# Two modulated token-mixing layers over 512 main and 256 context tokens

A Trainium2 kernel in Tile, and a series of changes to it. Each change is traced through the code, then its result is given.

The kernel runs two modulated layers over 768 tokens of width 1024, and most matmuls use float32r operands split into a high and a low part. In its start phase the sync queue loads weights and tokens, ScalarE, GpSimdE and VectorE normalise the tokens, TensorE transposes them into PSUM, and `keep_x` copies the result into `raw`. `mod_mm`, `mod_rows` and `mod_cols` compute the modulation scales and shifts, `h_hi` applies them, `h_lo` takes the low part, and `first_mm` accumulates the first projection into the two `acc0` tiles. In this phase PSUM is shared by two `acc` slots in `pacc` and one slot each for `qk`, `tp` and `hp` in `pmisc`. Data dependencies and slot releases order the engines, and `ko` keeps the instruction that it wraps behind the one issued just before it in program order on its engine.

## The inputs

The reference program's inputs, by name, type and shape:

~~~text
x: float32 [1, 512, 1024]
c: float32 [1, 1024]
ctx: float32 [1, 256, 1024]
c_ctx: float32 [1024]
w_mod: float32 [2, 1024, 3072]
b_mod: float32 [2, 3072]
g_pre: float32 [2, 1024]
g_post: float32 [2, 1024]
ab_w_in: float32 [1, 1024, 7184]
ab_b_gate: float32 [1, 16]
ab_conv: float32 [1, 3, 2048]
ab_mnorm: float32 [1, 1024]
ab_pool_w: float32 [1, 4, 256, 256]
ab_pool_scale: float32 [1, 1024]
ab_w_out: float32 [1, 2048, 1024]
c_w_in: float32 [1, 1024, 2560]
c_sink: float32 [1, 16]
c_w_out: float32 [1, 1024, 1024]
~~~

## The kernel

This version passes the check below. Parts that the changes do not touch are left out, as marked.

~~~python
from contextlib import ExitStack
import numpy as np
import concourse.bass as bass
import concourse.tile as tile
from concourse import mybir
from concourse.masks import make_identity
from concourse._compat import with_exitstack
F32 = mybir.dt.float32
F32R = mybir.dt.float32r
AF = mybir.ActivationFunctionType
ALU = mybir.AluOpType
AX = mybir.AxisListType
PSUM = bass.MemoryType.PSUM
DRAM = bass.MemoryType.DRAM
P = 128
D = 1024
KT = D // P
NX = 512
NC = 256
T = NX + NC
NT = T // P
H = 4
DH = 256
NGATE = 16
GATE = 7 * D
EPS = 1e-6
NEG = -1.0e30
NATIVE = 3
WARM = 10
XB = 6
H32G = ()
HIG = ()
LOADS = ('m0 x0 x1 m1 x2 x3 x4 x5 p0 m2', 'm3 p1', 'm4 p2', 'm5 p3', 'm6 g', 'm7 p4', 'p5', 'p6', 'p7')
SPL = (0, 1, 1, 1, 1, 1, 1, 1)
CL = 0
SPE = 'av'
WRING = 3
W1 = 1
FIRST = 3
WMB = 4
SQ = ()
PAUSE = 0
OPAUSE = 0
RATE = 2.2
ORATE = 1.5
ORATE0 = 1.5
OD = 0
SWITCH = 11
TRQ = 4
PRE = 0
NE = 2
WS1 = 3
WR1 = 6
ORD = '00 01 02 03 10 11 12 13 20 21 22 30 23 31 32 33'
EF = 4
TRT = 't'
RP = 2
LAG = 1
EARLY = 0
RG = ''
OGG = 3
OHG = 1
WOHI = 'aa'
SLOT = 6.3
# ... lines 65 to 67 left out
MARK = (3, 0)
SEQ = 'k01 v01 x5 s3 k2 v2 t x4 k5 t v5 t x3 k4 t v4 k3 t v3 t'
WOL = (0, 1, 3, 3)
CUTS = (0, 512, 1024)
JO = (2, 1, 0)
NB = 3
FIN = ((0, 3), (4, 7), (8, 11))
SCALE = 'a'
MARKD = (2, 0)
SN = (1, 1, 1, 1)
SK = 3.0
LEAD = 6.0
YT = 8.0
WB = 4
WSB = 3
GG = (3.0, 1.0, 1.5, 2.0, 2.5)
VK = (8, 8, 8)
HF = 0
C1 = 0
F0 = 2
YS = 1.2
SIDE = 4
WINDOWS = (2, 4, 8, 16)
PAD = 8
GRID_W = 64
AH = 16
KVH = 4
AD = 64
BIG_POS = 60.0
def f32(ap):
    return ap.bitcast(F32)
@with_exitstack
def tile_trunk(ctx: ExitStack, tc: tile.TileContext, x, c, ctx_in, c_ctx, w_mod, b_mod, g_pre, g_post,
# ... lines 101 to 103 left out
    V, S, G, PE, SY = nc.vector, nc.scalar, nc.gpsimd, nc.tensor, nc.sync
# ... lines 105 to 107 left out
    cst = ctx.enter_context(tc.tile_pool(name="cst", bufs=1))
    dram = ctx.enter_context(tc.tile_pool(name="dram", bufs=1, space=DRAM))
    ident = cst.tile([P, P], F32, name="ident")
    make_identity(nc, ident)
    eps_c = cst.tile([P, 1], F32, name="eps_c")
    G.memset(eps_c, EPS)
    mhalf = cst.tile([P, 8], F32, name="mhalf")
    G.memset(mhalf, -0.5)
    one_c = cst.tile([P, 1], F32, name="one_c")
    G.memset(one_c, 1.0)
    warm = cst.tile([P, 1], F32, name="warm")
    S.activation(warm, one_c, AF.Tanh)
    ones = cst.tile([P, P], F32, name="ones")
    G.memset(ones, 1.0)
    def split(src, hi, lo, hi_eng="a", lo_eng=None):
        if hi_eng == "a":
            S.copy(hi, src)
        elif hi_eng == "g":
            G.tensor_copy(hi, src)
        else:
            V.tensor_copy(hi, src)
        (lo_eng or V).tensor_tensor(lo, src, f32(hi), op=ALU.subtract)
    def ko(ins):
        tc.keep_in_program_order(ins)
    def rstd_from(ssq, n, width, pool, name):
        r = pool.tile([P, width], F32, tag="rs_" + name, name="rs_" + name)
        G.tensor_scalar(r, ssq, 1.0 / n, EPS, op0=ALU.mult, op1=ALU.add)
        r2 = pool.tile([P, width], F32, tag="rr_" + name, name="rr_" + name)
        G.tensor_tensor(r2, r, mhalf[:, 0:width], op=ALU.pow)
        return r2
    cv = cst.tile([P, 144], F32, name="cv")
    cs = cst.tile([P, 2, KT], F32, name="cs")
    A = [cst.tile([P, KT, 2], F32, name=f"A{l}") for l in range(2)]
    Bm = [cst.tile([P, KT, 2], F32, name=f"B{l}") for l in range(2)]
    b1 = [cst.tile([P, KT], F32, name=f"b1_{l}") for l in range(2)]
    mn4 = cst.tile([P, KT], F32, name="mn4")
    ps2 = cst.tile([P, KT], F32, name="ps2")
    kcw = cst.tile([P, 48], F32, name="kcw")
    CC, CBM, CGP = 0, (16, 40), (64, 72)
    CPS, CMN, CCV = 80, 88, 96
    def mod_ab(l, kt, sh, sc):
        V.tensor_scalar(A[l][:, kt, :], sc, b1[l][:, kt:kt + 1], cv[:, CGP[l] + kt:CGP[l] + kt + 1],
                        op0=ALU.add, op1=ALU.mult)
        V.tensor_scalar(Bm[l][:, kt, :], sh, cv[:, CBM[l] + kt:CBM[l] + kt + 1], None, op0=ALU.add)
    l0 = ctx.enter_context(ExitStack())
    hp_pool = l0.enter_context(tc.tile_pool(name="hT", bufs=1, reuse_waits="tile"))
    hhi = [hp_pool.tile([P, T], F32R, name=f"hhi{k}") for k in range(KT)]
    hlo = [hp_pool.tile([P, T], F32R, name=f"hlo{k}") for k in range(KT)]
    wp = l0.enter_context(tc.tile_pool(name="wp", bufs=6, reuse_waits="tile"))
    pacc = l0.enter_context(tc.tile_pool(name="pacc", bufs=2, space=PSUM, reuse_waits="tile"))
    pmisc = l0.enter_context(tc.tile_pool(name="pmisc", bufs=1, space=PSUM, reuse_waits="tile"))
    KH = KT // 2
    WG = 256 + NGATE
    def load_q(src, col0, nm, pool=None, lo_eng=None, his=None, los=None, parts=range(4), width=256, pin=False):
        his, los = [] if his is None else his, [] if los is None else los
        for i in parts:
            ws = wp.tile([P, 2, 256], F32, tag="ws", name=f"ws_{nm}{i}", bufs=WSB if width == WG else WS1)
            pl, sfx = (wp, "") if pool is None else (pool, f"{nm}{i}")
            hi = pl.tile([P, 2, width], F32R, tag="whi" + sfx, name=f"whi_{nm}{i}")
            lo = pl.tile([P, 2, width], F32R, tag="wlo" + sfx, name=f"wlo_{nm}{i}")
# ... lines 168 to 176 left out
    def new_acc(nm):
        return pacc.tile([P, 1024], F32, tag="acc", name="acc_" + nm)
    QO, KO, VO, OO, ZO, UO, GO = 0, D, 2 * D, 3 * D, 4 * D, 5 * D, 6 * D
    win = w_in[0]
    OFF = {"q": QO, "k": KO, "v": VO, "o": OO, "z": ZO, "u": UO, "g": GO}
# ... lines 182 to 187 left out
    def split_next():
        ws, hi, lo = later.pop(0)
        ko((G.tensor_copy if SPE[0] == "g" else S.copy)(hi, ws))
        ko((G if SPE[1] == "g" else V).tensor_tensor(lo, ws, f32(hi), op=ALU.subtract))
    def load0(c_, parts, pin=False):
        if c_ < len(chunks0):
            kind, h = chunks0[c_]
            loaded0.setdefault(c_, ([], []))
            load_q(win_c, OFF[kind] + h * DH, f"{kind}{h}", None, None, *loaded0[c_], parts, WG, pin)
            if c_ == 0:
                for i in parts:
                    split(wg[:, 2 * i:2 * i + 2, :], *(w_[i][:, :, 256:WG] for w_ in loaded0[0]))
    def dense_units():
        for c_, (kind, h) in enumerate(chunks0):
# ... lines 202 to 212 left out
            for gi, grp in enumerate(groups):
                if wide and gi == 0:
                    acc = pmisc.tile([P, 1024], F32, tag="qk", name="acc_v04")
# ... lines 216 to 220 left out
                for j, k in units:
# ... lines 222 to 232 left out
                    if (j, k) in (units[-7], units[-5]) and gi == len(groups) - 1:
                        load0(c_ + 1, (2 if (j, k) == units[-7] else 3,))
                    if not by_row or k % 2:
                        yield 0.64 if by_row else 0.96
                held.append((kind, h, grp, acc))
                while kind in "ug" and kind not in evict0 and gi == 1:
                    yield None
                if kind in evict0:
# ... lines 241 to 246 left out
    def run(us):
        owed[0] += us
        while owed[0] > 0:
            d = next(stream0, None)
            if d is None:
                owed[0] = 0.0
                break
            owed[0] -= d
    def upto(kind, h, each=None):
        spent = 0.0
        while (kind, h) not in done0:
            spent += 0.96
            if each and spent > SK:
# ... lines 260 to 264 left out
    with ExitStack() as st0:
        sp = st0.enter_context(tc.tile_pool(name="start", bufs=1, reuse_waits="tile"))
        vr1 = sp.tile([16, P], F32, name="vr1")
        vr2 = sp.tile([P, P], F32, name="vr2")
        SY.dma_start(vr1, vecs[0:16, :])
        wmod0 = []
        def load_mod0(kt):
            halves = []
            for j in range(2):
                wst = sp.tile([P, KH, 2 * P], F32, tag="wmod", name=f"wmod0_{kt}{j}", bufs=2 * WRING)
                n = KH * 2 * P
                ko(SY.dma_start(wst.rearrange("p k c -> p (k c)"), w_mod_0[kt][:, j * n:j * n + n]))
                halves.append(wst)
            wmod0.append(halves)
        xs = {}
        def load_x(t):
            xs[t] = sp.tile([P, D], F32, tag="xs", name=f"xs{t}", bufs=XB)
            ko(SY.dma_start(xs[t], src_tiles[t]))
        SY.dma_start(vr2, vecs[16:144, :])
        wg = sp.tile([P, KT, NGATE], F32, name="wg")
        bgb = cst.tile([P, NGATE], F32, name="bgb")
        def load_gate():
            ko(SY.dma_start(wg, win[:, GATE:GATE + NGATE].rearrange("(k p) c -> p k c", p=P)))
            ko(SY.dma_start(bgb, b_gate[0:1, :].to_broadcast([P, NGATE])))
        pv = pmisc.tile([P, 512], F32, tag="tp", name="pv")
        PE.transpose(pv[:, 0:16], vr1, ident[0:16, 0:16])
        V.tensor_copy(cv[:, 0:16], pv[:, 0:16])
        pw = pmisc.tile([P, 1024], F32, tag="qk", name="pw")
        for _ in range(WARM):
            ko(PE.transpose(pw[:, 0:P], ident, ident))
        th = sp.tile([P, 16], F32, name="th")
        S.activation(th, cv[:, 0:16], AF.Tanh, scale=0.5)
        t1 = sp.tile([P, 16], F32, name="t1c")
        V.scalar_tensor_tensor(t1, th, 1.0, cv[:, 0:16], op0=ALU.add, op1=ALU.mult)
        V.tensor_scalar(cs.rearrange("p w k -> p (w k)"), t1, 0.5, None, op0=ALU.mult)
        c4 = sp.tile([P, KT, P], F32R, name="c4")
        c4f = sp.tile([P, KT, P], F32, name="c4f")
        G.memset(c4f, 0.0)
        chh = sp.tile([P, KT, 2], F32R, name="chh")
# ... lines 304 to 308 left out
        sel = sp.tile([4, 2], F32, name="sel")
        V.tensor_tensor(sel, ident[0:4, 0:2], ident[0:4, 2:4], op=ALU.add)
        acc0 = []
        HALVES = (0, NX), (NX, T)
        def first_mm(kt, i, outs=(0, 1), parts=(0, 1)):
            ww, hx = ((0, hhi), (0, hlo), (1, hhi))[i]
            for o in outs:
                lh = wq0[ww][kt // 2][:, kt % 2, o * P:(o + 1) * P]
                for a, b in (HALVES[w] for w in parts):
                    ko(PE.matmul(acc0[o][:, a:b], lh, hx[kt][:, a:b], start=(kt == 0 and i == 0),
                                 stop=(kt == KT - 1 and i == 1)))
        psms, rsbs, wms, h32s = {}, {}, {}, {}
        def mod_hi(kt, j):
            wmh = sp.tile([P, KH, 2 * P], F32R, tag="wmh", name=f"wmh{kt}{j}", bufs=WMB)
            ko((G.tensor_copy if (kt + j) % 8 in HIG else S.copy)(wmh, wmod0[kt][j]))
            wms[kt, j] = [wmh]
        def mod_lo(kt, j):
            wml = sp.tile([P, KH, 2 * P], F32R, tag="wml", name=f"wml{kt}{j}", bufs=WMB)
            ko(V.tensor_tensor(wml, wmod0[kt][j], f32(wms[kt, j][0]), op=ALU.subtract))
            wms[kt, j].append(wml)
        def mod_mm(kt):
            psm = psms[kt] = pmisc.tile([P, 512], F32, tag=("hp", "tp")[kt % 2], name=f"psm{kt}")
            for j in range(2):
                for k in range(KH):
                    if kt < NATIVE:
                        ko(PE.matmul(psm[0:2, 0:256], cs[:, :, KH * j + k], wmod0[kt][j][:, k, :],
                                     start=(j == 0 and k == 0), stop=(j == 1 and k == KH - 1)))
                        continue
                    for i, ww in enumerate(wms[kt, j]):
                        ko(PE.matmul(psm[:, 0:256], c4[:, KH * j + k, :], ww[:, k, :],
                                     start=(j == 0 and k == 0 and i == 0), stop=(j == 1 and k == KH - 1 and i == 1)))
        def mod_rows(kt):
            rsb = rsbs[kt] = sp.tile([4, 256], F32, tag="rsb", name=f"rsb{kt}", bufs=2)
            nr = 2 if kt < NATIVE else 4
            ko(V.tensor_copy(rsb[0:nr], psms[kt][0:nr, 0:256]))
        def mod_cols(kt):
            nr = 2 if kt < NATIVE else 4
            psm = psms[kt]
            for w in range(2):
                ko(PE.matmul(psm[:, 256 + 2 * w:258 + 2 * w], rsbs[kt][0:nr, w * P:(w + 1) * P], sel[0:nr], start=True,
                             stop=True))
            mod_ab(0, kt, psm[:, 256:258], psm[:, 258:260])
        def norm_x(t):
            junk = sp.tile([P, D], mybir.dt.bfloat16, tag="junk", name=f"junk{t}", bufs=1)
            ssq = sp.tile([P, 1], F32, tag="ssq", name=f"ssq{t}", bufs=3)
            if t in SQ:
                ko(V.scalar_tensor_tensor(junk, xs[t], 1.0, xs[t], op0=ALU.mult, op1=ALU.mult, accum_out=ssq))
            else:
                ko(S.activation(junk, xs[t], AF.Square, accum_out=ssq))
            r = rstd_from(ssq, D, 1, sp, f"x{t}")
            return lambda: ko(V.tensor_scalar(xs[t], xs[t], r, None, op0=ALU.mult))
        def turn_x(t):
            pt = pmisc.tile([P, 1024], F32, tag="qk", name=f"xT{t}") if t % 2 else new_acc(f"xT{t}")
            for kt in range(KT):
                ko(PE.transpose(pt[:, kt * P:(kt + 1) * P], xs[t][:, kt * P:(kt + 1) * P], ident))
            return pt.rearrange("p (k q) -> p k q", q=P)
        def keep_x(t, pt):
            ts_ = slice(t * P, (t + 1) * P)
            ko(S.copy(raw[0][:, :, ts_], pt[:, 0:4, :]))
            ko(V.tensor_copy(raw[1][:, :, ts_], pt[:, 4:8, :]))
        def h_hi(kt, parts=None):
            if kt not in h32s:
                h32s[kt] = sp.tile([P, T], F32, tag="h32", name=f"h32_{kt}", bufs=2)
            h32 = h32s[kt]
            for w, (a, b) in enumerate(HALVES):
                if parts is None or w in parts:
                    rw, sc, bi = raw[kt // 4][:, kt % 4, a:b], A[0][:, kt, w:w + 1], Bm[0][:, kt, w:w + 1]
                    ko(S.activation(h32[:, a:b], rw, AF.Identity, scale=sc, bias=bi))
            a, b = HALVES[parts[0]] if parts else (0, T)
            ko(S.copy(hhi[kt][:, a:b], h32[:, a:b]))
        def h_lo(kt):
            ko(V.tensor_tensor(hlo[kt], h32s[kt], f32(hhi[kt]), op=ALU.subtract))
        raw = [sp.tile([P, 4, T], F32, name=f"raw{b}") for b in range(2)]
        def loads(n):
            return [(a[0], [int(d) for d in a[1:]]) for a in LOADS[n].split()]
        def load_p(p):
            if p < 4:
                load_q(win_c, QO, "q0", None, None, *wq0, (p,), WG, True)
            else:
                load0(0, (p - 4,), True)
        def load_more(n):
            for what, a in loads(n):
                dict(m=load_mod0, x=load_x, g=load_gate, p=load_p)[what](*a)
        def split_mod(kt, js=(0, 1)):
            for j in js if kt < KT else ():
                mod_hi(kt, j)
                mod_lo(kt, j)
        wq0 = [], []
        load_more(0)
        pv2 = pmisc.tile([P, 512], F32, tag="hp", name="pv2")
        PE.transpose(pv2[:, 0:128], vr2, ident)
        V.tensor_copy(cv[:, 16:144], pv2[:, 0:128])
        for l in range(2):
# ... lines 402 to 406 left out
        V.tensor_scalar(kv[:, :, 8:16], kv[:, :, 8:16], 1.0 / 16.0, None, op0=ALU.mult)
        turned, scale = {}, {}
        def squares(*ts):
            for t in ts:
                scale[t] = norm_x(t)
        def turn(*ts, scaled=0):
            for t in ts[scaled:]:
                scale[t]()
            for t in ts:
                turned[t] = turn_x(t)
        mod_mm(0)
        squares(0)
        turn(0)
        squares(1)
        mod_rows(0)
        turn(1)
        mod_cols(0)
        mod_mm(1)
        keep_x(0, turned[0])
        squares(2)
        keep_x(1, turned[1])
        squares(3)
        turn(2, 3)
        mod_rows(1)
        squares(4, 5)
        keep_x(2, turned[2])
        scale[4]()
        keep_x(3, turned[3])
        scale[5]()
        mod_cols(1)
        turn(4, 5, scaled=2)
        mod_mm(2)
        split_next()
        keep_x(4, turned[4])
        keep_x(5, turned[5])
        acc0.extend(new_acc(f"q0{m}") for m in range(2))
        h_hi(0, (0,))
        first_mm(0, 0, parts=(0,))
        h_hi(0, (1,))
        mod_rows(2)
        mod_cols(2)
        h_lo(0)
        for kt in range(KT):
            load_more(kt + 1)
            if kt + 1 == KT:
# ... lines 452 to 454 left out
                break
            two = kt + 2 < KT
            split_mod(kt + 3, (0,))
            if kt == 0:
                first_mm(kt, 0, parts=(1,))
            h_hi(kt + 1)
            if two and kt:
                mod_mm(kt + 2)
                mod_rows(kt + 2)
            h_lo(kt + 1)
            if kt + 3 < KT:
# ... lines 466 to 468 left out
            if two and kt:
                mod_cols(kt + 2)
            if kt + 3 < KT:
                mod_lo(kt + 3, 1)
            first_mm(kt, 2)
            first_mm(kt, 1)
# ... lines 475 to 479 left out
    ggd = [dram.tile([1, D], F32, name=f"ggd{i}") for i in range(3)]
    ysp = [dram.tile([P, T], F32, name=f"ysp{i}") for i in range(16)]
    with ExitStack() as sth:
        hd = sth.enter_context(tc.tile_pool(name="heads", bufs=1, reuse_waits="tile"))
        cvp = sth.enter_context(tc.tile_pool(name="cvp", bufs=2, reuse_waits="tile"))
        def conv_block(acc, ci, dsth, dstl, nm):
            t1 = cvp.tile([P, T], F32, tag="cv1", name="cv1_" + nm, bufs=2)
            S.activation(t1, acc[:, 0:T], AF.Copy, scale=kcw[:, 16 + ci:17 + ci])
            for a, b_ in ((0, NX), (NX, T)):
                V.scalar_tensor_tensor(t1[:, a + 1:b_], acc[:, a:b_ - 1], kcw[:, ci:ci + 1], t1[:, a + 1:b_],
# ... lines 490 to 493 left out
        def qk_tiles(nm, h, m):
            hi = hd.tile([P, T], F32R, tag=f"{nm}h{m}", name=f"{nm}h{h}{m}")
            lo = hd.tile([P, T], F32R, tag=f"{nm}l{m}", name=f"{nm}l{h}{m}")
            return hi, lo
        qk, vt, ot_, zt_ = {}, {}, {}, {}
        def evict_qk(kind, h, m, acc):
            qk[kind, h, m] = qk_tiles(kind, h, m)
            conv_block(acc, (0 if kind == "q" else 8) + 2 * h + m, *qk[kind, h, m], f"{kind}{h}{m}")
        def evict_v(kind, h, tiles, acc):
            if h not in vt:
                vt[h] = [hd.tile([P, NT, DH], F32R, tag=f"v{s_}", name=f"v{s_}{h}", bufs=2) for s_ in "hl"]
# ... lines 505 to 509 left out
        def evict_oz(kind, h, tiles, acc):
            d = ot_ if kind == "o" else zt_
            if h not in d:
                d[h] = at.tile([P, NT, DH], F32, tag=f"{kind}t", name=f"{kind}t{h}", bufs=1)
            n, t0 = len(tiles), tiles[0]
            tv = d[h][:, t0:t0 + n, :]
            S.activation(tv, acc[:, 0:n, :], AF.Tanh, scale=0.5)
            if kind == "z":
                V.scalar_tensor_tensor(tv, tv, 1.0, acc[:, 0:n, :], op0=ALU.add, op1=ALU.mult)
# ... lines 519 to 521 left out
        gp = sth.enter_context(tc.tile_pool(name="gates", bufs=1, reuse_waits="tile"))
        bias_d = gp.tile([P, NT, 2, H], F32, name="bias_d")
        bias_a = gp.tile([P, NT, 2, H], F32, name="bias_a")
        bias_f = gp.tile([P, NT, 2, H], F32, name="bias_f")
        em = gp.tile([P, NT, 2, H], F32, name="em")
        qv = gp.tile([P, NT, 2, H], F32, name="qv")
        msk = [gp.tile([P, P], F32, name=f"msk{d}") for d in range(2)]
# ... lines 529 to 532 left out
        with ExitStack() as stg:
            gt = stg.enter_context(tc.tile_pool(name="gtmp", bufs=1, reuse_waits="tile"))
            tri = [gt.tile([P, P], F32, name=f"tri{d}") for d in range(2)]
# ... lines 536 to 538 left out
            gtok = gt.tile([P, NT, NGATE], F32, name="gtok")
            pads = [gt.tile([P, NT, 2, 64], F32, name=f"pad{w}") for w in range(2)]
# ... lines 541 to 544 left out
            nt_ = gt.tile([P, NT, NGATE], F32, name="nt")
# ... lines 546 to 549 left out
            lf = gt.tile([P, NT, 2, H], F32, name="lf")
            li = gt.tile([P, NT, 2, H], F32, name="li")
# ... lines 552 to 555 left out
            mrow = [gt.tile([H, T], F32, name=f"mrow{d}") for d in range(2)]
            run(GG[0])
            for t0, t1 in ((4, 6), (0, 4)):
                rows = pmisc.tile([P, 1024], F32, tag="qk", name=f"tg{t0}")
# ... lines 560 to 564 left out
                lrow = gt.tile([P, 512], F32, tag="lrow", name=f"lrow{t0}", bufs=1)
# ... lines 566 to 574 left out
            pc = pmisc.tile([P, 512], F32, tag="hp", name="pc")
# ... lines 576 to 578 left out
            pcs = gt.tile([P, 3, 3, 2, 2, H], F32, name="pcs")
            V.tensor_copy(pcs.rearrange("p i c e d h -> p (i c e d h)"), pc[:, 0:3 * W8])
            b = gt.tile([P, 3, 2, 2, H], F32, name="bcum")
            tot = gt.tile([P, 3, 2, H], F32, name="tot")
# ... lines 583 to 588 left out
            pm = pmisc.tile([P, 512], F32, tag="hp", name="pm")
# ... lines 590 to 594 left out
            mc = gt.tile([P, NT, 2, H], F32, name="mc")
# ... lines 596 to 611 left out
            pq_ = pmisc.tile([P, 512], F32, tag="hp", name="pq_")
            run(GG[3])
            ko(PE.transpose(pq_[0:W8, 0:P], qv.rearrange("p t d h -> p (t d h)"), ident))
            qrow = gt.tile([W8, P], F32, name="qrow")
            V.tensor_copy(qrow, pq_[0:W8, 0:P])
            qdr = dram.tile([NT, 2, H, P], F32, name="qdr")
            SY.dma_start(qdr.rearrange("t d h s -> (t d h) s"), qrow)
        at = sth.enter_context(tc.tile_pool(name="attn", bufs=2, reuse_waits="tile"))
        ssqh = gp.tile([P, NT], F32, name="ssqh")
        mp = sth.enter_context(tc.tile_pool(name="mp", bufs=2, reuse_waits="tile"))
        csb = mp.tile([P, 2, D], F32, name="csb", bufs=1)
        SY.dma_start(csb[:, 0, :], c[0:1, :].to_broadcast([P, D]))
        SY.dma_start(csb[:, 1, :], c_ctx.unsqueeze(0).to_broadcast([P, D]))
        for i in range(4):
            w_, hs_ = i // 2, slice((i % 2) * 512, (i % 2) * 512 + 512)
            cth = mp.tile([P, 512], F32, tag="mjk", name=f"cth{i}", bufs=1)
# ... lines 628 to 630 left out
        md = mp.tile([P, 2, KT, 2, 2], F32, name="md", bufs=1)
        def mods1(kt, ops):
            def item(which, hf):
                wst = mp.tile([P, 512], F32, tag="wmt", name=f"wmt{kt}{which}{hf}", bufs=WB)
                r0 = which * D + kt * P
                SY.dma_start(wst, w_mod_t[r0:r0 + P, hf * 512:hf * 512 + 512])
                for w_ in range(2):
                    yield
                    jk = mp.tile([P, 512], F32, tag="mjk", name=f"mjk{kt}{which}{w_}{hf}", bufs=1)
# ... lines 640 to 645 left out
        def gate_half(l, w, n, ops):
# ... lines 647 to 649 left out
            def item(k):
                wst = mp.tile([P, 512], F32, tag="wmt", name=f"wmg{nm}{k}", bufs=WB)
                SY.dma_start(wst, w_mod[l][k * P:(k + 1) * P, cols])
                yield
                if k == 0:
                    acc.append(mp.tile([P, 512], F32, tag="macc", name="macc" + nm, bufs=1))
# ... lines 656 to 658 left out
            def last():
                gpb = mp.tile([P, 512], F32, tag="wmt", name=f"gpb{nm}", bufs=WB)
# ... lines 661 to 663 left out
                pg_ = pmisc.tile([P, 512], F32, tag="hp", name=f"pgm{nm}")
# ... lines 665 to 668 left out
        GH = [(0, 0, 0), (0, 0, 1), (0, 1, 0), (0, 1, 1), (1, 0, 0), (1, 0, 1)]
# ... lines 670 to 674 left out
        def side_work():
            while side and len(begun) < WB - 1:
                begun.append(side.pop(0))
                next(begun[-1])
            if begun and next(begun[0], 0) == 0:
                begun.pop(0)
        upto("k", 0)
        for h in range(H):
            qb = at.tile([P, 2, T], F32, tag="qb", name=f"qb{h}", bufs=1)
# ... lines 684 to 686 left out
            hs = at.tile([P, NT, DH], F32, tag="hs", name=f"hs{h}", bufs=1)
            order = (4, 5, 0, 1, 2, 3)
            es, rows, turned = {}, {}, {}
            def decays(t):
                isx = t < 4
                ts_ = slice(t * P, (t + 1) * P)
                ef = at.tile([P, T], F32, tag="ef", name=f"ef{h}{t}")
                eb = at.tile([P, T], F32, tag="eb", name=f"eb{h}{t}")
# ... lines 695 to 715 left out
            def scores(t):
# ... lines 717 to 719 left out
                pq = pmisc.tile([P, 1024], F32, tag="qk", name=f"pq{h}{t}")
                den = at.tile([P, 4], F32, tag="den", name=f"den{h}{t}")
# ... lines 722 to 740 left out
                rd = at.tile([P, 2], F32, tag="rd", name=f"rd{h}{t}")
# ... lines 742 to 752 left out
            def turn(t, part):
                if t not in turned:
                    turned[t] = (at.tile([P, NT, P], F32R, tag="sh", name=f"sh{h}{t}"),
                                 at.tile([P, NT, P], F32R, tag="sl", name=f"sl{h}{t}"))
                sh, sl = turned[t]
                g = ((0, 1, 2), (3, 4, 5))[part] if t < 4 else (4, 5)
                n = len(g)
                tp = pmisc.tile([P, 512], F32, tag="tp", name=f"stp{h}{t}{g[0]}")
                for j, s in enumerate(g):
                    ko(PE.transpose(tp[:, j * P:(j + 1) * P], rows[t][:, s * P:(s + 1) * P], ident))
                tv = tp[:, 0:n * P].rearrange("p (s q) -> p s q", q=P)
                split(tv, sh[:, g[0]:g[0] + n, :], sl[:, g[0]:g[0] + n, :])
            def values(t):
# ... lines 766 to 768 left out
                ph = pmisc.tile([P, 512], F32, tag="hp", name=f"ph{h}{t}")
# ... lines 770 to 775 left out
            def side_n(i):
                for _ in range(SN[i]):
                    side_work()
# ... lines 779 to 813 left out
            for m in range(2):
                yt = cvp.tile([P, T], F32, tag="cv1", name=f"yt{h}{m}", bufs=2)
                ci = 2 * h + m
                for g0, g1 in ((0, 4), (4, 6)):
                    run(YT if m == 0 and g0 == 0 else YS)
                    tp = pmisc.tile([P, 512], F32, tag="tp", name=f"ytp{h}{m}{g0}")
# ... lines 820 to 827 left out
    with ExitStack() as stp:
        pp = stp.enter_context(tc.tile_pool(name="pool", bufs=2, reuse_waits="tile"))
        ups = []
        W_P = PAD + NX + PAD + NC + PAD
        WU = NX + PAD + NC
        for i in range(2):
            up = pp.tile([P, W_P], F32, name=f"up{i}", bufs=1)
# ... lines 835 to 837 left out
        def pool_consts(g):
            ivt = pp.tile([P, WU], F32, tag="ivt", name=f"ivt{g}", bufs=1)
            SY.dma_start(ivt, inv_cnt[g:g + 1, :].to_broadcast([P, WU]))
            pws = pp.tile([P, 2, DH], F32, tag="pws", name=f"pws{g}", bufs=1)
            SY.dma_start(pws, pool_w[0, g].rearrange("(k p) c -> p k c", p=P))
            pwh = pp.tile([P, 2, DH], F32R, tag="pwh", name=f"pwh{g}")
            pwl = pp.tile([P, 2, DH], F32R, tag="pwl", name=f"pwl{g}")
            split(pws, pwh, pwl)
            cst_g[g] = ivt, pwh, pwl
        def evict_u(kind, g, m, acc):
# ... lines 848 to 851 left out
            for step in range(g + 1):
                nxt = pp.tile([P, W_P], F32, tag=f"win{step % 2}", name=f"win{g}{m}{step}", bufs=1)
# ... lines 854 to 860 left out
            df = pp.tile([P, WU], F32, tag="df", name=f"df{g}{m}", bufs=1)
            V.tensor_tensor(df, cur[:, PAD:PAD + WU], ivt, op=ALU.mult)
            V.tensor_tensor(df, df, up[:, PAD:PAD + WU], op=ALU.subtract)
            dh = pp.tile([P, WU], F32R, tag="dh", name=f"dh{g}{m}", bufs=3)
            dl = pp.tile([P, WU], F32R, tag="dl", name=f"dl{g}{m}", bufs=3)
# ... lines 866 to 869 left out
        def evict_g(kind, g, m, acc):
            z = pp.tile([P, T], F32, tag="zg", name=f"zg{g}{m}")
            a = S.activation(z, acc[:, 0:T], AF.Tanh, scale=0.5)
            b = V.scalar_tensor_tensor(z, z, 1.0, acc[:, 0:T], op0=ALU.add, op1=ALU.mult)
            if (g, m) == MARK:
                marks.update(a=a.ins, b=b.ins)
            zg[g, m] = z
        def mix(g):
            _, pwh, pwl = cst_g[g]
            for m in range(2):
# ... lines 880 to 885 left out
                yt = pp.tile([P, T], F32, tag="ytp", name=f"ytp{g}{m}")
# ... lines 887 to 899 left out
    x1 = [dram.tile([P, D], F32, name=f"x1_{t}") for t in range(4)]
    r1 = ctx.enter_context(ExitStack())
    h1p = r1.enter_context(tc.tile_pool(name="h1p", bufs=1, reuse_waits="tile"))
    h1h = [h1p.tile([P, KT, P], F32R, name=f"h1h{t}") for t in range(4)]
    h1l = [h1p.tile([P, KT, P], F32R, name=f"h1l{t}") for t in range(4)]
    wp = r1.enter_context(tc.tile_pool(name="wp1", bufs=WR1, reuse_waits="tile"))
    r1c = ctx.enter_context(ExitStack())
    wkv = r1c.enter_context(tc.tile_pool(name="wkv", bufs=1, reuse_waits="tile"))
    h1cp = r1c.enter_context(tc.tile_pool(name="h1cp", bufs=1, reuse_waits="tile"))
    h1h += [h1cp.tile([P, KT, P], F32R, name=f"h1h{t}") for t in (4, 5)]
    h1l += [h1cp.tile([P, KT, P], F32R, name=f"h1l{t}") for t in (4, 5)]
    fcs = ctx.enter_context(ExitStack())
    fc = fcs.enter_context(tc.tile_pool(name="fc", bufs=1, reuse_waits="tile"))
    gg = [fc.tile([P, D], F32, name=f"gg{i}") for i in range(2)]
    fx = fcs.enter_context(tc.tile_pool(name="fx", bufs=2, reuse_waits="tile"))
    def finish0(t, acc, pt_pool, pt_tag):
        w_ = 0 if t < 4 else 1
        xr = fx.tile([P, D], F32, tag="xr", name=f"xr{t}")
        SY.dma_start(xr, src_tiles[t])
        junk = fx.tile([P, D], F32, tag="junk", name=f"junko{t}", bufs=1)
        ssq = fx.tile([P, 1], F32, tag="ssq", name=f"ssqo{t}")
# ... lines 921 to 926 left out
        jk = fx.tile([P, D], F32, tag="jk", name=f"jk{t}")
        ssq = fx.tile([P, 1], F32, tag="ssq", name=f"sq{t}")
# ... lines 929 to 935 left out
        for b in range(2):
            hx = fx.tile([P, 4, P], F32, tag=f"hx{b}", name=f"hx{t}{b}", bufs=1)
            tp = pt_pool.tile([P, 512], F32, tag=f"{pt_tag}{b}", name=f"h1t{t}{b}", bufs=1)
# ... lines 939 to 949 left out
    AQ, AK, AV, AZ = 0, D, D + KVH * AD, D + 2 * KVH * AD
    wkk = wvv = None
    with ExitStack() as sto:
        op_ = sto.enter_context(tc.tile_pool(name="op", bufs=2, side="right", reuse_waits="tile"))
        po = sto.enter_context(tc.tile_pool(name="po", bufs=3, space=PSUM, reuse_waits="tile"))
        src, fin = {}, {}
        for gi, tiles in enumerate(((0, 1, 2), (3, 4, 5))):
            ny = len(tiles) * P
            accs = [po.tile([P, D], F32, tag="po", name=f"po{t}") for t in tiles]
            c0 = tiles[0] * P
            for k in range(16):
                with ExitStack() as after:
# ... lines 962 to 964 left out
                    ws = op_.tile([P, D], F32, tag="ows", name=f"ows{gi}{k}", bufs=2)
                    SY.dma_start(ws, w_out[0, k * P:(k + 1) * P, :])
                    ys = op_.tile([P, 384], F32, tag="oys", name=f"oys{gi}{k}")
                    SY.dma_start(ys[:, 0:ny], ysp[k][:, c0:c0 + ny])
                    whi = op_.tile([P, D], F32R, tag="owh", name=f"owh{gi}{k}")
                    wlo = op_.tile([P, D], F32R, tag="owl", name=f"owl{gi}{k}")
                    yhi = op_.tile([P, 384], F32R, tag="oyh", name=f"oyh{gi}{k}")
                    ylo = op_.tile([P, 384], F32R, tag="oyl", name=f"oyl{gi}{k}")
# ... lines 973 to 994 left out
            for j in JO:
                t = tiles[j]
                src[t] = fc.tile([P, D], F32, tag="yv", name=f"yv{t}", bufs=3)
                (S.copy if j % 2 else V.tensor_copy)(src[t], accs[j])
    with ExitStack() as sta:
        ap = sta.enter_context(tc.tile_pool(name="ap", bufs=2, side="right", reuse_waits="tile"))
        psM = sta.enter_context(tc.tile_pool(name="psM", bufs=1, space=PSUM, reuse_waits="tile"))
        psf = sta.enter_context(ExitStack())
        psF = psf.enter_context(tc.tile_pool(name="psF", bufs=1, space=PSUM, reuse_waits="tile"))
        snk = ap.tile([P, AH], F32, name="snk", bufs=1)
        SY.dma_start(snk, c_sink[0:1, :].to_broadcast([P, AH]))
        nsk = ap.tile([P, AH], F32, name="nsk", bufs=1)
        V.tensor_scalar(nsk, snk, -1.0, None, op0=ALU.mult)
        kTh = ap.tile([P, KVH, T], F32R, name="kTh", bufs=1)
        kTl = ap.tile([P, KVH, T], F32R, name="kTl", bufs=1)
        vS = ap.tile([P, NT, KVH, P], F32R, name="vS", bufs=1)
        apr = cosb = sinb = None
        def open_rope():
            nonlocal apr, cosb, sinb
            stk = sta.enter_context(ExitStack())
            apr = stk.enter_context(tc.tile_pool(name="apr", bufs=2, side="right", reuse_waits="tile"))
            cosb = apr.tile([P, 4, AD], F32, name="cosb", bufs=1)
            sinb = apr.tile([P, 4, AD], F32, name="sinb", bufs=1)
# ... lines 1018 to 1021 left out
        def dense1(w, tiles, nm):
# ... lines 1023 to 1025 left out
            acc = psM.tile([P, 512], F32, tag="pv" if third else "acc", name="acc1" + nm, bufs=1 if third else 2)
# ... lines 1027 to 1033 left out
        def rope(src, t, nm):
            sv = src.rearrange("p (h c) -> p h c", c=AD)
            t1 = apr.tile([P, 4, AD], F32, tag="rp1", name="rp1" + nm, bufs=RP)
            t2 = apr.tile([P, 4, AD], F32, tag="rp2", name="rp2" + nm, bufs=1)
# ... lines 1038 to 1043 left out
        def k_part(tiles):
            acc = dense1(wkk, tiles, f"k{tiles[0]}")
            for j, t in enumerate(tiles):
                kr = rope(acc[:, j, :], t, f"k{t}") if t < 4 else acc[:, j, :].rearrange("p (h c) -> p h c", c=AD)
                kk = apr.tile([P, 4, 2, AD], F32, tag="kst", name=f"kk{t}")
                S.copy(kk, kr.unsqueeze(2).to_broadcast([P, 4, 2, AD]))
                turns.append((kk.rearrange("p h w c -> p h (w c)"), t))
        def k_turn():
            kk, t = turns.pop(0)
            tp = psM.tile([P, 512], F32, tag="tp", name=f"trk{t}", bufs=2)
            for hh in range(4):
                ko(PE.transpose(tp[:, hh * P:(hh + 1) * P], kk[:, hh, :], ident))
            ts_ = slice(t * P, (t + 1) * P)
            split(tp.rearrange("p (h q) -> p h q", q=P), kTh[:, :, ts_], kTl[:, :, ts_])
        def v_part(tiles):
            acc = dense1(wvv, tiles, f"v{tiles[0]}")
            t0, t1 = tiles[0], tiles[-1] + 1
            av = acc.rearrange("p t (h c) -> p t h c", c=AD)
            split(av, vS[:, t0:t1, :, 0:AD], vS[:, t0:t1, :, AD:P])
        woh, wol, ya = [], [], {}
        def load_wo(k, pool, stage, ring=4, sb=2):
            hi = pool.tile([P, D], F32R, tag="woh", name=f"woh{k}", bufs=ring)
            lo = pool.tile([P, D], F32R, tag="wol", name=f"wol{k}", bufs=ring)
            for j in range(2):
                sl = slice(j * 512, j * 512 + 512)
                ws = stage.tile([P, 512], F32, tag="ws", name=f"wos{k}{j}", bufs=sb)
# ... lines 1070 to 1095 left out
        psS = sta.enter_context(tc.tile_pool(name="psS", bufs=2, space=PSUM, reuse_waits="tile"))
        psE = sta.enter_context(tc.tile_pool(name="psE", bufs=1, space=PSUM, reuse_waits="tile"))
        r1c.close()
        aprs.close()
        woe = sta.enter_context(tc.tile_pool(name="woe", bufs=1, side="right", reuse_waits="tile"))
        for k in range(NE):
            load_wo(k, woe, wp, NE, WS1)
        apq = sta.enter_context(tc.tile_pool(name="apq", bufs=2, side="right", reuse_waits="tile"))
        ogp = sta.enter_context(tc.tile_pool(name="ogp", bufs=1, side="right", reuse_waits="tile"))
        og = [ogp.tile([P, KT, P], F32, name=f"og{i}") for i in range(4)]
        ap2 = sta.enter_context(tc.tile_pool(name="ap2", bufs=2, side="right", reuse_waits="tile"))
        aprs = open_rope()
        mA = ap2.tile([P, 640], F32, name="mA", bufs=1)
        m0 = ap2.tile([P, 512], F32, name="m0", bufs=1)
# ... lines 1110 to 1114 left out
        def key_tiles(i):
            return [4, 5] + list(range(max(0, i - 1), min(4, i + 2)))
        class Att:
            def __init__(self, g, i):
                self.g, self.i, self.nm = g, i, f"{g}{i}"
                self.keys = key_tiles(i)
                self.n = len(self.keys) * P
                self.mx = ap2.tile([P, 4], F32, tag="mx", name="mx" + self.nm)
                self.den = ap2.tile([P, 4], F32, tag="dn", name="dn" + self.nm)
                self.ps, self.hl, self.pv = [], [], None
            def score(self, hh):
# ... lines 1126 to 1128 left out
                def mm(dst, head, k0, w):
                    lhs = qTs[g][:, head, i * P:(i + 1) * P]
                    for pi, kk in enumerate((kTh, kTl)):
                        ko(PE.matmul(dst, lhs, kk[:, g, k0:k0 + w], start=(pi == 0), stop=(pi == 1)))
                if hh == 0 and n > 512:
                    self.edge = psE.tile([P, 512], F32, tag="E", name="E" + self.nm)
                    for head in range(4):
                        mm(self.edge[:, head * P:(head + 1) * P], head, (b0 + 2) * P, P)
                pS = psS.tile([P, 512], F32, tag="S", name="S" + nm)
                mm(pS[:, 0:256], hh, NX, 256)
                mm(pS[:, 256:512], hh, b0 * P, 256)
                p_ = ap2.tile([P, 640], F32, tag="p", name="p" + nm, bufs=8)
# ... lines 1141 to 1148 left out
                if hh == 3:
                    es = ap2.tile([P, 4], F32, tag="es", name="es" + self.nm)
# ... lines 1151 to 1154 left out
            def turn(self, j):
                tp = psM.tile([P, 512], F32, tag="tp", name=f"pt{self.nm}{j}", bufs=2)
                for hh in range(4):
                    ko(PE.transpose(tp[:, hh * P:(hh + 1) * P], self.ps[hh][:, j * P:(j + 1) * P], ident))
                ph_ = ap2.tile([P, 512], F32R, tag="ph", name=f"ph{self.nm}{j}", bufs=LAG + 1)
                pl_ = ap2.tile([P, 512], F32R, tag="pl", name=f"pl{self.nm}{j}", bufs=LAG + 1)
                split(tp, ph_, pl_)
                self.hl.append((ph_, pl_))
            def values(self, j):
                if j == 0:
                    self.pv = psM.tile([P, 512], F32, tag="pv", name="pv" + self.nm)
                for pi, pp_ in enumerate(self.hl[j]):
                    ko(PE.matmul(self.pv, vS[:, self.keys[j], self.g, :], pp_, start=(j == 0 and pi == 0),
                                 stop=(j == len(self.keys) - 1 and pi == 1)))
            def gate(self):
                gz = ap2.tile([P, 4, AD], F32, tag="gz", name="gz" + self.nm)
                V.scalar_tensor_tensor(gz, zts[self.g][:, self.i, :].rearrange("p (h c) -> p h c", c=AD), 0.5,
                                       self.den.unsqueeze(2).to_broadcast([P, 4, AD]), op0=ALU.mult, op1=ALU.mult)
                tg = psM.tile([P, 512], F32, tag="tp", name="tg" + self.nm, bufs=2)
# ... lines 1174 to 1176 left out
                self.gt = ap2.tile([P, 2, P], F32, tag="gt", name="gt" + self.nm)
                S.copy(self.gt, tg[:, 0:256].rearrange("p (j q) -> p j q", q=P))
            def close(self):
                g, pvv = self.g, self.pv.rearrange("p (j e q) -> p j e q", e=2, q=P)
                ot = ap2.tile([P, 2, P], F32, tag="ot", name="ot" + self.nm)
# ... lines 1182 to 1188 left out
        def load_chunk(c_, parts=range(4)):
            kind, g = chunks[c_]
            loaded.setdefault(c_, ([], []))
            load_q(cwin_c, (AQ if kind == "q" else AZ) + g * 256, f"{kind}{g}", None, G, *loaded[c_], parts)
        pend, efree = [], [True]
        def tr_q(qs, g, t0):
            if TRT == "E":
                tp = psE.tile([P, 512], F32, tag="E", name=f"trq{g}{t0}")
            else:
                tp = psM.tile([P, 512], F32, tag="tp", name=f"trq{g}{t0}", bufs=2)
# ... lines 1199 to 1211 left out
        def projections():
            for c_, t0 in [(c_, t0) for c_ in range(len(chunks)) for t0 in (0, 2)]:
                kind, g = chunks[c_]
                if t0 == 0:
                    if kind == "q":
                        qTs[g] = apq.tile([P, 4, NX], F32R, tag="qT", name=f"qT{g}")
                    else:
                        zts[g] = apq.tile([P, 4, 256], F32, tag="zt", name=f"zt{g}")
                hi, lo = loaded[c_]
                acc = psM.tile([P, 512], F32, tag="acc", name=f"acc1{kind}{g}{t0}", bufs=2).rearrange("p (t c) -> p t c", c=256)
# ... lines 1222 to 1246 left out
        def out_prep(i, b):
            ohl = ohp.tile([P, 2, 4, P], F32R, tag="ohl", name=f"ohl{i}{b}", bufs=2)
            split(og[i][:, 4 * b:4 * b + 4, :], ohl[:, 0], ohl[:, 1], lo_eng=G if b < OHG else V)
            ohls[i, b] = ohl
        def out_part(i, b):
            if b == 0:
                ya[i] = ohp.tile([P, D], F32, tag="ya", name=f"ya{i}", bufs=4)
            else:
                xr1 = wo.tile([P, D], F32, tag="xr1", name=f"xr1_{i}", bufs=2)
                SY.dma_start(xr1, x1[i])
                ss = ohp.tile([P, 4], F32, tag="ss", name=f"ss{i}", bufs=2)
            ohl, yg = ohls[i, b], []
            cuts = CUTS if (i, b) == (3, 1) else (0, 512, D)
            for n, (a, e) in enumerate(zip(cuts, cuts[1:])):
                ns, w = slice(a, e), e - a
                acc = psM.tile([P, 512], F32, tag="acc", name=f"fin{i}{b}{n}", bufs=2)[:, 0:w]
# ... lines 1263 to 1270 left out
                else:
                    V.tensor_tensor(y, acc, y, op=ALU.add)
                    jk = ohp.tile([P, 512], F32, tag="jk", name=f"fjk{i}{n}", bufs=1)
# ... lines 1274 to 1276 left out
                    else:
                        yg.append(ap2.tile([P, 640], F32, tag="p", name=f"yg{i}{n}", bufs=8)[:, 0:w])
# ... lines 1279 to 1291 left out
        def pump():
            while len(prepped) < len(parts):
                p = parts[len(prepped)]
                if p not in ready or len(prepped) - sum(("o",) + q in done for q in parts) >= 2:
                    break
                out_prep(*p)
                prepped.append(p)
# ... lines 1299 to 1306 left out
        def step(gen):
            try:
                next(gen)
                return True
            except StopIteration:
                return False
        proj = projections()
        def need(*keys):
            while not all(k_ in done for k_ in keys):
                if not step(proj):
                    while pend:
                        pend.pop(0)()
# ... lines 1319 to 1336 left out
        for r in range(18):
            if r == SWITCH:
# ... lines 1339 to 1344 left out
                ohp = sta.enter_context(tc.tile_pool(name="ohp", bufs=1, side="right", reuse_waits="tile"))
                wo = sta.enter_context(tc.tile_pool(name="wo", bufs=1, reuse_waits="tile"))
                for k in range(NE, 4):
                    load_wo(k, wo, wo)
                ggx1 = wo.tile([P, D], F32, name="ggx1")
# ... lines 1350 to 1383 left out
_NAMES = ['x', 'c', 'ctx', 'c_ctx', 'w_mod', 'b_mod', 'g_pre', 'g_post', 'ab_w_in', 'ab_b_gate', 'ab_conv',
          'ab_mnorm', 'ab_pool_w', 'ab_pool_scale', 'ab_w_out', 'c_w_in', 'c_sink', 'c_w_out']
def _more(inputs):
    wt = np.ascontiguousarray(np.asarray(inputs['w_mod'])[1, :, 0:2 * D].T)
    wm0 = np.asarray(inputs['w_mod'])[0, :, 0:2 * D].reshape(KT, P, 2, KT, P)
    wm0 = np.ascontiguousarray(wm0.transpose(3, 1, 0, 2, 4)).reshape(KT, P, KT * 2 * P)
    vecs = np.concatenate([np.asarray(inputs[n_]).reshape(-1, P) for n_ in (
        'c', 'c_ctx', 'b_mod', 'g_pre', 'ab_pool_scale', 'ab_mnorm', 'ab_conv')])
    return {'w_mod_t': wt, 'w_mod_0': wm0, 'win_c': _chunks(np.asarray(inputs['ab_w_in'])[0, :, 0:GATE]),
            'cwin_c': _chunks(np.asarray(inputs['c_w_in'])[0]), 'vecs': vecs, **_consts()}
def _chunks(w):
    n = w.shape[1] // 256
    w = w.reshape(4, 2, P, n, 256).transpose(3, 0, 2, 1, 4)
    return np.ascontiguousarray(w).reshape(n, 4, P, 512)
# ... lines 1398 to 1412 left out
_OUTS = [((1, NX, D), 'float32')]
def kernel(**inputs):
# ... lines 1415 to 1420 left out
    for name, a in every.items():
        a = np.ascontiguousarray(a)
        arrays[f"in_{name}_dram"] = a
        args.append(nc.dram_tensor(f"in_{name}_dram", a.shape, mybir.dt.from_np(a.dtype), kind="ExternalInput").ap())
    for i, (shape, dtype) in enumerate(_OUTS):
        dt = mybir.dt.from_np(np.dtype(dtype))
        args.append(nc.dram_tensor(f"out_{i}_dram", shape, dt, kind="ExternalOutput").ap())
# ... lines 1428 to 1432 left out
~~~

## The check

Each version is built for the chip and then run in the instruction-level simulator with its race detector on. The run must end, and the outputs must be finite and agree with the reference within bounds. A version can fail by a data race (a PSUM bank conflict among them), a semaphore race, a deadlock, NaN or inf, wrong values, a read of memory that it has not written, or a refusal by the build. The simulator fills memory that was never written with NaN and refuses most reads of bytes that still belong to an earlier tile. Tile gives a tile its slot at its first write; tiles of one tag take their slots in the order in which the code first writes them, while other ready work may be reordered; a deadlock over slots is found when the kernel is built.

## Change 1, to the kernel above

~~~diff
--- before.py
+++ after.py
@@ -462,15 +462,17 @@
                 mod_mm(kt + 2)
                 mod_rows(kt + 2)
             h_lo(kt + 1)
-            if kt + 3 < KT:
+            if kt + 3 < KT and kt + 3 >= NATIVE:
                 mod_hi(kt + 3, 1)
             if kt:
                 first_mm(kt, 0)
-            if two and kt:
+            if two and not CL:
                 mod_cols(kt + 2)
-            if kt + 3 < KT:
+            if kt + 3 < KT and kt + 3 >= NATIVE:
                 mod_lo(kt + 3, 1)
             first_mm(kt, 2)
+            if two and CL:
+                mod_cols(kt + 2)
             first_mm(kt, 1)
             for _ in range(SPL[kt]):
                 split_next()
~~~

The change tests `kt + 3 >= NATIVE` before the second-half `mod_hi` and `mod_lo`, and issues `mod_cols(kt + 2)` whenever `two` holds, at a position chosen by `CL`. Two things are to be checked: whether `mod_cols(2)`, issued again at `kt == 0`, finds `psms[2]` and `rsbs[2]` intact and leaves `A[0]` and `Bm[0]` correct, and whether `mod_mm` still finds every `wms` half it reads.

With `CL = 0` only the first `mod_cols` branch runs, for `kt` 0 to 5, so `kt == 0` alone gains a call. It reads `rsbs[2]` and writes columns 256 to 259 of `psms[2]`. A tile keeps its slot until its last access. The `rsb` ring has two slots, and its next tiles, `rsbs[3]` and `rsbs[4]`, come at `kt == 1` and `kt == 2`, after this call. `psms[2]` lies in `hp`, whose next tile is `psms[4]`, also at `kt == 2`. Both tiles are intact. Each matmul has `start=True`; the Trainium skill's PSUM page says this overwrites its own columns and clears only written-bits elsewhere in the bank. `mod_ab` computes from `psm`, `b1` and `cv`, which it never writes, so `A[0]` and `Bm[0]` receive the same values, before `h_hi(2)` at `kt == 1`.

The test `kt + 3 >= NATIVE` is `kt + 3 >= 3`, true on every trip. For `kt` 0 to 4, `split_mod(kt + 3, (0,))` fills half 0 and `mod_hi`, `mod_lo` fill half 1 of indices 3 to 7. `mod_mm(kt + 2)` reads indices 3 to 7 one trip later each, so every half exists.

Verdict: it passes the check.

Result: the version passed the check.

## Change 2, to the kernel above

~~~diff
--- before.py
+++ after.py
@@ -289,9 +289,6 @@
         pv = pmisc.tile([P, 512], F32, tag="tp", name="pv")
         PE.transpose(pv[:, 0:16], vr1, ident[0:16, 0:16])
         V.tensor_copy(cv[:, 0:16], pv[:, 0:16])
-        pw = pmisc.tile([P, 1024], F32, tag="qk", name="pw")
-        for _ in range(WARM):
-            ko(PE.transpose(pw[:, 0:P], ident, ident))
         th = sp.tile([P, 16], F32, name="th")
         S.activation(th, cv[:, 0:16], AF.Tanh, scale=0.5)
         t1 = sp.tile([P, 16], F32, name="t1c")
@@ -358,7 +355,7 @@
             r = rstd_from(ssq, D, 1, sp, f"x{t}")
             return lambda: ko(V.tensor_scalar(xs[t], xs[t], r, None, op0=ALU.mult))
         def turn_x(t):
-            pt = pmisc.tile([P, 1024], F32, tag="qk", name=f"xT{t}") if t % 2 else new_acc(f"xT{t}")
+            pt = pmisc.tile([P, 1024], F32, tag="qk", name=f"xT{t}") if t % 2 or t > 3 else new_acc(f"xT{t}")
             for kt in range(KT):
                 ko(PE.transpose(pt[:, kt * P:(kt + 1) * P], xs[t][:, kt * P:(kt + 1) * P], ident))
             return pt.rearrange("p (k q) -> p k q", q=P)
~~~

The change deletes the `WARM` transposes into `pw` and moves `xT4` from `pacc` to the single `qk` slot of `pmisc`. Two things are to be checked: whether `keep_x(4)`, issued after `turn(4, 5)`, can free `qk` for `xT5` without needing PE work queued behind `xT5`'s transposes, and whether both `acc0` tiles get `pacc` slots only after `xT0` and `xT2` are read.

`qk` has one slot, first written by `xT1`, `xT3`, `xT4`, `xT5`. `pw` had no reader, so nothing misses it. `keep_x(3)` is issued before `turn(4, 5, scaled=2)` and frees the slot for `xT4`. On PE come eight transposes of `xT4`, eight of `xT5`, then `mod_mm(2)`. Ahead of `keep_x(4)` on V stand `scale[5]()`, the `mod_ab` of `mod_cols(1)` and the subtract of `split_next()`; on S, the squares, earlier `keep_x` copies and the split's copy. The last PE result these need is `mod_cols(1)`, issued before `xT4`. `keep_x(4)` therefore runs while `xT5` waits, and hands over the slot.

`pacc` has two slots, now first written by `xT0`, `xT2`, `acc0[0]`, `acc0[1]`. `keep_x(0)` and `keep_x(2)` are issued before `first_mm` and need none of its results, so each `acc0` tile gets a slot whose readers are done. `start` is set at `kt == 0`, `i == 0` for columns 0:512 and 512:768, two separate 2 KiB banks. The Trainium skill's PSUM page says such a matmul overwrites, so old transposes are not summed.

Verdict: it passes the check.

Result: the version passed the check.

## Change 3, to the kernel above

~~~diff
--- before.py
+++ after.py
@@ -428,23 +428,22 @@
         squares(3)
         turn(2, 3)
         mod_rows(1)
-        squares(4, 5)
+        mod_cols(1)
+        mod_mm(2)
         keep_x(2, turned[2])
-        scale[4]()
+        squares(4)
         keep_x(3, turned[3])
-        scale[5]()
-        mod_cols(1)
-        turn(4, 5, scaled=2)
-        mod_mm(2)
+        squares(5)
         split_next()
-        keep_x(4, turned[4])
-        keep_x(5, turned[5])
+        turn(4, 5)
         acc0.extend(new_acc(f"q0{m}") for m in range(2))
         h_hi(0, (0,))
         first_mm(0, 0, parts=(0,))
-        h_hi(0, (1,))
         mod_rows(2)
         mod_cols(2)
+        keep_x(4, turned[4])
+        keep_x(5, turned[5])
+        h_hi(0, (1,))
         h_lo(0)
         for kt in range(KT):
             load_more(kt + 1)
~~~

The change issues `mod_cols(1)` and `mod_mm(2)` earlier and moves `keep_x(4)` and `keep_x(5)` behind `first_mm(0, 0, parts=(0,))` and `mod_cols(2)`. Two things are to be checked: whether `keep_x(4)` can free `xT4`'s `pacc` slot for `acc0[1]` without needing PE work queued behind that `first_mm`, and whether `h_hi(0, (1,))` reads `raw` only after both `keep_x` calls wrote it.

`pacc` has two `acc` slots, first written by `xT0`, `xT2`, `xT4`, `acc0[0]`, `acc0[1]` in that order. `keep_x(0)` frees one for `xT4`, and `keep_x(2)` frees one for `acc0[0]`. `acc0[1]` needs the slot of `xT4`, which both copies of `keep_x(4)` must read first. On PE, all under `ko`, `first_mm(0, 0, parts=(0,))` writes `acc0[0]`, then `acc0[1]`, and the two matmuls of `mod_cols(2)` follow. On V come `mod_rows(2)`, the two `V.tensor_scalar` of `mod_ab`, then the copy of `keep_x(4)`, which `ko` keeps behind them.

The circle closes. The `acc0[1]` matmul waits for `xT4` to be released; the V copy that releases it stands behind `mod_ab`; `mod_ab` reads `psm[:, 256:258]` and `psm[:, 258:260]`; the matmuls writing those columns stand behind the `acc0[1]` matmul. `acc0[0]` is open until `kt == KT - 1`, so zero of two slots are free.

At the second place, `keep_x(4)` and `keep_x(5)` write columns 512:640 and 640:768 of `raw` before `h_hi(0, (1,))` reads them. That order holds, but the build cannot schedule past the slot.

Verdict: it deadlocks.

Result: the version deadlocked.

~~~text
DeadlockException: Deadlock detected!
Tile acc_q01_343 (needed by I-348, InstMatmult from kernel.py::318) is waiting for a slot of tag 'acc' of pool 'pacc' (bufs=2); all of that tag's slots are held by acc_q00_342, acc_xT4_324.
Tile wmod0_60_509 (needed by I-510, InstDMACopy from kernel.py::276) is waiting for a slot of tag 'wmod' of pool 'start' (bufs=6); all of that tag's slots are held by wmod0_30_362, wmod0_31_364, wmod0_40_393, wmod0_41_395, wmod0_50_451, wmod0_51_453.
If the tiles on a line above must be live at the same time, raise bufs= for their tag or give some of them another tag.
  line 1427, in kernel: with tile.TileContext(nc) as tc:
~~~

## Change 4, on top of change 2

~~~diff
--- before.py
+++ after.py
@@ -26,11 +26,10 @@
 EPS = 1e-6
 NEG = -1.0e30
 NATIVE = 3
-WARM = 10
 XB = 6
 H32G = ()
 HIG = ()
-LOADS = ('m0 x0 x1 m1 x2 x3 x4 x5 p0 m2', 'm3 p1', 'm4 p2', 'm5 p3', 'm6 g', 'm7 p4', 'p5', 'p6', 'p7')
+LOADS = ('m0 x0 x1 m1 x2 x3 p0 m2 x4 x5', 'm3 p1', 'm4 p2', 'm5 p3', 'm6 g', 'm7 p4', 'p5', 'p6', 'p7')
 SPL = (0, 1, 1, 1, 1, 1, 1, 1)
 CL = 0
 SPE = 'av'
@@ -406,17 +405,15 @@
         def squares(*ts):
             for t in ts:
                 scale[t] = norm_x(t)
-        def turn(*ts, scaled=0):
-            for t in ts[scaled:]:
+        def turn(*ts):
+            for t in ts:
                 scale[t]()
             for t in ts:
                 turned[t] = turn_x(t)
         mod_mm(0)
-        squares(0)
-        turn(0)
-        squares(1)
+        squares(0, 1)
         mod_rows(0)
-        turn(1)
+        turn(0, 1)
         mod_cols(0)
         mod_mm(1)
         keep_x(0, turned[0])
@@ -425,23 +422,22 @@
         squares(3)
         turn(2, 3)
         mod_rows(1)
-        squares(4, 5)
+        mod_cols(1)
+        mod_mm(2)
         keep_x(2, turned[2])
-        scale[4]()
+        squares(4)
         keep_x(3, turned[3])
-        scale[5]()
-        mod_cols(1)
-        turn(4, 5, scaled=2)
-        mod_mm(2)
+        squares(5)
         split_next()
-        keep_x(4, turned[4])
-        keep_x(5, turned[5])
+        turn(4, 5)
         acc0.extend(new_acc(f"q0{m}") for m in range(2))
         h_hi(0, (0,))
         first_mm(0, 0, parts=(0,))
-        h_hi(0, (1,))
         mod_rows(2)
         mod_cols(2)
+        keep_x(4, turned[4])
+        keep_x(5, turned[5])
+        h_hi(0, (1,))
         h_lo(0)
         for kt in range(KT):
             load_more(kt + 1)
~~~

The change deletes the constant `WARM`, loads `p0` and `m2` before `x4` and `x5`, and reorders the start so `keep_x(4)` and `keep_x(5)` follow `mod_cols(2)`. Two things are to be checked: whether `keep_x(4)` can free `qk` for `xT5` without needing PE work queued behind `xT5`'s transposes, and whether `first_mm(0, 0, parts=(0,))` needs only `raw` columns and weights already produced.

`qk` has `bufs=1`, and both `xT4` and `xT5` use it, since `turn_x` takes `qk` for `t > 3`. `xT5` can be written only after both copies of `keep_x(4)` have read `xT4`. PE's `ko` order is `xT4`, `xT5`, `first_mm(0, 0, parts=(0,))`, then the two matmuls of `mod_cols(2)`. V's order is `mod_rows(2)`, the two `V.tensor_scalar` of `mod_ab`, then the `ko` copy of `keep_x(4)`, which keeps its place behind them.

So the first transpose of `xT5` waits for the one slot, held by `xT4`. `xT4` waits for the V copy, the copy stands behind `mod_ab`, and `mod_ab` needs columns 256 to 259 of `psms[2]`. The matmuls that write them are queued on PE behind `xT5`. One slot, one holder, none free: the circle is closed.

`first_mm(0, 0, parts=(0,))` reads `hhi[0][:, 0:512]`, made from `raw` columns of token tiles 0 to 3, which `keep_x(0)` to `keep_x(3)` wrote, and weights of `p0`, now loaded earlier. Its operands do not depend on `xT5`, yet on PE it stands behind those transposes.

Verdict: it deadlocks.

Result: the version deadlocked.

~~~text
DeadlockException: Deadlock detected!
Tile xT5_322 (needed by I-323, InstMatmult from kernel.py::359) is waiting for a slot of tag 'qk' of pool 'pmisc' (bufs=1); all of that tag's slots are held by xT4_313.
Tile wmod0_60_498 (needed by I-499, InstDMACopy from kernel.py::275) is waiting for a slot of tag 'wmod' of pool 'start' (bufs=6); all of that tag's slots are held by wmod0_30_351, wmod0_31_353, wmod0_40_382, wmod0_41_384, wmod0_50_440, wmod0_51_442.
If the tiles on a line above must be live at the same time, raise bufs= for their tag or give some of them another tag.
  line 1421, in kernel: with tile.TileContext(nc) as tc:
~~~

## Change 5, on top of change 2

~~~diff
--- before.py
+++ after.py
@@ -30,7 +30,7 @@
 XB = 6
 H32G = ()
 HIG = ()
-LOADS = ('m0 x0 x1 m1 x2 x3 x4 x5 p0 m2', 'm3 p1', 'm4 p2', 'm5 p3', 'm6 g', 'm7 p4', 'p5', 'p6', 'p7')
+LOADS = ('m0 x0 x1 m1 x2 x3 p0 m2 x4 x5', 'm3 p1', 'm4 p2', 'm5 p3', 'm6 g', 'm7 p4', 'p5', 'p6', 'p7')
 SPL = (0, 1, 1, 1, 1, 1, 1, 1)
 CL = 0
 SPE = 'av'
@@ -406,17 +406,15 @@
         def squares(*ts):
             for t in ts:
                 scale[t] = norm_x(t)
-        def turn(*ts, scaled=0):
-            for t in ts[scaled:]:
+        def turn(*ts):
+            for t in ts:
                 scale[t]()
             for t in ts:
                 turned[t] = turn_x(t)
         mod_mm(0)
-        squares(0)
-        turn(0)
-        squares(1)
+        squares(0, 1)
         mod_rows(0)
-        turn(1)
+        turn(0, 1)
         mod_cols(0)
         mod_mm(1)
         keep_x(0, turned[0])
@@ -425,23 +423,22 @@
         squares(3)
         turn(2, 3)
         mod_rows(1)
-        squares(4, 5)
+        mod_cols(1)
+        mod_mm(2)
         keep_x(2, turned[2])
-        scale[4]()
+        squares(4)
         keep_x(3, turned[3])
-        scale[5]()
-        mod_cols(1)
-        turn(4, 5, scaled=2)
-        mod_mm(2)
+        squares(5)
         split_next()
-        keep_x(4, turned[4])
-        keep_x(5, turned[5])
+        turn(4, 5)
         acc0.extend(new_acc(f"q0{m}") for m in range(2))
         h_hi(0, (0,))
         first_mm(0, 0, parts=(0,))
-        h_hi(0, (1,))
         mod_rows(2)
         mod_cols(2)
+        keep_x(4, turned[4])
+        keep_x(5, turned[5])
+        h_hi(0, (1,))
         h_lo(0)
         for kt in range(KT):
             load_more(kt + 1)
~~~

The change loads `p0` and `m2` before `x4` and `x5`, pairs `turn(0, 1)`, and issues `keep_x(4)` and `keep_x(5)` after `mod_cols(2)`. Two things are to be checked: whether `keep_x(4)` can release `qk` to `xT5` while `first_mm` and the `mod_cols(2)` matmuls stand behind `xT5` on PE, and whether `mod_mm(2)` takes the `hp` slot only after `psms[0]`'s last reader.

In the version it starts from, `turn_x` puts `xT4` and `xT5` into `qk`, a tag with one slot. `turn(4, 5)` issues eight `ko` transposes for each, so the ninth opens `xT5` and needs `xT4` released by the S and V copies of `keep_x(4)`. Those copies now come after `mod_cols(2)`. That call puts two `ko` matmuls on PE, behind `xT5` and `first_mm`, and two `V.tensor_scalar` of `mod_ab` on V that read their output. The V copy of `keep_x(4)` is under `ko` and stays behind those two.

Followed round, `xT5` waits for `xT4`'s slot, `xT4` for the V copy, the copy for `mod_ab`, `mod_ab` for the `mod_cols(2)` matmuls, and these for `xT5` on PE. No member can move, and `qk` has no second slot.

`psms[0]` holds `hp`, and its last reader is the `mod_ab` inside `mod_cols(0)`. That needs only matmuls issued ahead of `mod_mm(1)`, and `mod_mm(2)` comes after `mod_cols(1)`, so `hp` changes hands safely. `mod_rows(2)` gets its input too; the start phase stops at `qk`.

Verdict: it deadlocks.

Result: the version deadlocked.

~~~text
DeadlockException: Deadlock detected!
Tile xT5_322 (needed by I-323, InstMatmult from kernel.py::360) is waiting for a slot of tag 'qk' of pool 'pmisc' (bufs=1); all of that tag's slots are held by xT4_313.
Tile wmod0_60_498 (needed by I-499, InstDMACopy from kernel.py::276) is waiting for a slot of tag 'wmod' of pool 'start' (bufs=6); all of that tag's slots are held by wmod0_30_351, wmod0_31_353, wmod0_40_382, wmod0_41_384, wmod0_50_440, wmod0_51_442.
If the tiles on a line above must be live at the same time, raise bufs= for their tag or give some of them another tag.
  line 1422, in kernel: with tile.TileContext(nc) as tc:
~~~
